# A change to a kernel

A Trainium2 kernel in Tile for eight cores. Each change is traced through the code before it is run; then its result is given, and at the end why.

## The inputs

From the reference program:

~~~python
D_MODEL = 1024
BATCH = 1
SEQ = 512
DEPTH = 1
D_CONV = D_MODEL // 2
CONV_W = 3
D_RWKV = D_MODEL // 2
HEAD_SIZE = 64
N_HEADS = D_RWKV // HEAD_SIZE
DECAY_LORA = 64
ICLR_LORA = 64
GATE_LORA = 128
GN_EPS = 64e-5
D_FF = 2816
RMS_EPS = 1e-6
COLS_A = 3 * D_CONV
COLS_B = 3 * D_RWKV + DECAY_LORA + ICLR_LORA + GATE_LORA
COLS_G = 2 * D_MODEL
COLS_IN = COLS_A + COLS_B + COLS_G
SPLIT_B = [D_RWKV, 2 * D_RWKV, 3 * D_RWKV, 3 * D_RWKV + DECAY_LORA, 3 * D_RWKV + DECAY_LORA + ICLR_LORA]
kernel_name = "hybrid_shortconv_rwkv7_macaron"
_first_inputs = setup_float32
_narrow_inputs = setup_float32
~~~

The reference program's inputs, by name, type and shape, before any split over the cores:

~~~text
x: bfloat16 [1, 512, 1024]
ffn1_norm: bfloat16 [1, 1024]
ffn1_w_gate: bfloat16 [1, 1024, 2816]
ffn1_w_up: bfloat16 [1, 1024, 2816]
ffn1_w_down: bfloat16 [1, 2816, 1024]
mix_norm: bfloat16 [1, 1024]
w_in: bfloat16 [1, 1024, 5376]
conv_w: bfloat16 [1, 3, 512]
w_out_a: bfloat16 [1, 512, 1024]
mu_b: bfloat16 [1, 1792]
w0: bfloat16 [1, 512]
w_decay_up: bfloat16 [1, 64, 512]
a0: bfloat16 [1, 512]
w_iclr_up: bfloat16 [1, 64, 512]
w_gate_up: bfloat16 [1, 128, 512]
k_k: bfloat16 [1, 512]
k_a: bfloat16 [1, 512]
r_k: bfloat16 [1, 8, 64]
ln_x_w: bfloat16 [1, 512]
ln_x_b: bfloat16 [1, 512]
w_out_b: bfloat16 [1, 512, 1024]
w_o: bfloat16 [1, 1024, 1024]
ffn2_norm: bfloat16 [1, 1024]
ffn2_w_gate: bfloat16 [1, 1024, 2816]
ffn2_w_up: bfloat16 [1, 1024, 2816]
ffn2_w_down: bfloat16 [1, 2816, 1024]
final_norm: bfloat16 [1024]
~~~

## The kernel

This version passes the check below. Parts that the changes do not touch are left out, as marked.

~~~python
import numpy as np
import ml_dtypes
import concourse.bass as bass
from concourse import mybir
F32 = mybir.dt.float32
BF = mybir.dt.bfloat16
I32 = mybir.dt.int32
ACT = mybir.ActivationFunctionType
ALU = mybir.AluOpType
C8 = ("core_a", "core_b", "hbm")
GROUPS = [list(range(8))]
T = 512
HW = 256
PW = HW + 4
NH = 2
CC = float(0.5 * np.exp(-0.5) * 64)
ECC = float(np.exp(CC))
ET = mybir.EngineType
EMC = float(np.exp(-CC))
LSC = float(0.5 * np.exp(-0.5))
def input_shard_spec():
    col = (None, None, C8)
    v1 = (None, C8)
    return {
        "ffn1_w_gate": col, "ffn1_w_up": col, "ffn1_w_down": (None, C8, None),
        "ffn2_w_gate": col, "ffn2_w_up": col, "ffn2_w_down": (None, C8, None),
        "mix_norm": v1, "ffn2_norm": v1, "final_norm": (C8,),
        "conv_w": col, "w_out_a": col, "w_out_b": col, "w_o": col,
        "w0": v1, "a0": v1, "k_k": v1, "k_a": v1, "ln_x_w": v1, "ln_x_b": v1,
        "w_decay_up": col, "w_iclr_up": col, "w_gate_up": col,
        "r_k": (None, C8, None),
    }
def consts():
    i = np.arange(128)
    s, t = i[:, None], i[None, :]
    same = lambda b: (s // b) == (t // b)
    mats = [np.eye(128)]
# ... lines 38 to 45 left out
    mats.append(same(8) & (s > t))
    return np.stack(mats, 1).astype(ml_dtypes.bfloat16)
def kernel(tc, ins, outs):
    nc = tc.nc
    out = outs[0]
    V, S, P, G, SP = nc.vector, nc.scalar, nc.tensor, nc.gpsimd, nc.sync
    cdram = nc.inline_tensor(consts(), name="cmats")
    with tc.sbuf_pool(name="w", bufs=1) as wp, \
         tc.sbuf_pool(name="tmp", bufs=2) as tp, \
         tc.sbuf_pool(name="wk", bufs=1) as kp_, \
         tc.psum_pool(name="pa", bufs=2) as pa, \
         tc.psum_pool(name="pb", bufs=4) as pb, \
         tc.psum_pool(name="px", bufs=2) as px:
        def sb(shape, dt, name):
            return wp.tile(shape, dt, name=name)
        xg1 = sb([128, 8, T], BF, "xg1")
        cm = sb([128, 9, 128], BF, "cm")
        prm = sb([128, 32], BF, "prm")
        pf = sb([128, 32], F32, "pf")
        wg = sb([128, 8, 352], BF, "wg")
        wu = sb([128, 8, 352], BF, "wu")
        wd = sb([128, 3, 1024], BF, "wd")
        win = sb([128, 8, 7, 128], BF, "win")
        wab = sb([128, 8, 128], BF, "wab")
        wo = sb([128, 8, 128], BF, "wo")
        wlo = sb([128, 64], BF, "wlo")
        wgu = sb([128, 64], BF, "wgu")
        xown = sb([128, 4, 128], BF, "xown")
        part = {h: sb([128, 8, HW], BF, f"part{h}") for h in range(NH)}
        xin = {h: part[h][:].rearrange("p (a b) f -> p a (b f)", a=2) for h in range(NH)}
        snd = {(s, h): sb([128, PW if s in "1xf" else HW], BF, f"snd{s}{h}") for s in "1ymxf" for h in range(NH)}
        rcv = {(s, h): sb([128, 8, PW if s in "1x" else HW], BF, f"rcv{s}{h}") for s in "1ymx" for h in range(NH)}
        for h in range(NH):
            rcv["f", h] = rcv["1", h]
        a2a = {(s, h): rcv[k, h][:] for s, k in ((1, "y"), (2, "m")) for h in range(NH)}
        pid = SP.partition_id()
        def col(ap):
            return ap.rearrange("(p o) -> p o", o=1)
        def load_x(h):
            SP.dma_start(out=xin[h], in_=ins["x"][0, h * HW:(h + 1) * HW, :].rearrange("(a p) d -> p a d", p=128))
        def load_gu(f, k0, k1):
            for (t_, n) in ((wg, "_w_gate"), (wu, "_w_up")):
                SP.dma_start(out=t_[:, k0:k1, :],
                             in_=ins[f + n][0, k0 * 128:k1 * 128, :].rearrange("(k p) c -> p k c", p=128))
        def load_down(f):
            SP.dma_start(out=wd[:, 0:2, :], in_=ins[f + "_w_down"][0, 0:256, :].rearrange("(k p) c -> p k c", p=128))
            SP.dma_start(out=wd[0:96, 2, :], in_=ins[f + "_w_down"][0, 256:352, :])
        V.memset(prm[:, 8:32], 0.0)
        mub = ins["mu_b"][0]
        smalls = [lambda j=j: SP.dma_start(out=prm[0:64, 8 + j:9 + j], in_=col(mub[bass.ds(pid * 64 + 512 * j, 64)]))
                  for j in range(3)]
        smalls.append(lambda: SP.dma_start(out=prm[:, 11:13], in_=mub[1536:1792].rearrange("(k p) -> p k", p=128)))
        for j, n in enumerate(("w0", "a0", "k_k", "k_a", "ln_x_w", "ln_x_b")):
            smalls.append(lambda j=j, n=n: SP.dma_start(out=prm[0:64, 13 + j:14 + j], in_=col(ins[n][0])))
        smalls.append(lambda: SP.dma_start(out=prm[0:64, 19:20], in_=col(ins["r_k"][0, 0])))
        smalls.append(lambda: SP.dma_start(out=prm[64:128, 20:23], in_=ins["conv_w"][0].rearrange("w c -> c w")))
        smalls.append(lambda: SP.dma_start(out=prm[:, 24:25], in_=col(ins["ffn2_norm"][0])))
        smalls.append(lambda: SP.dma_start(out=prm[:, 25:26], in_=col(ins["final_norm"])))
        smalls.append(lambda: SP.dma_start(out=wlo[0:64, :], in_=ins["w_decay_up"][0]))
        smalls.append(lambda: SP.dma_start(out=wlo[64:128, :], in_=ins["w_iclr_up"][0]))
        smalls.append(lambda: SP.dma_start(out=wgu[:], in_=ins["w_gate_up"][0]))
        def sm_(n):
            for _ in range(n):
                if smalls:
                    smalls.pop(0)()
        SP.dma_start(out=cm[:, 0, :], in_=cdram[:, 0, :])
        load_x(0)
        SP.dma_start(out=prm[:, 0:8], in_=ins["ffn1_norm"][0].rearrange("(k p) -> p k", p=128))
        for (t_, n) in ((wg, "_w_gate"), (wu, "_w_up")):
            for k0 in (0, 4):
                SP.dma_start(out=t_[:, k0:k0 + 4, :],
                             in_=ins["ffn1" + n][0, k0 * 128:k0 * 128 + 512, :].rearrange("(k p) c -> p k c", p=128))
        load_x(1)
        load_down("ffn1")
        SP.dma_start(out=xown[:], in_=ins["x"][0, :, bass.ds(pid * 128, 128)].rearrange("(a p) d -> p a d", p=128))
        SP.dma_start(out=prm[:, 23:24], in_=col(ins["mix_norm"][0]))
        win_s = ins["w_in"][0].rearrange("(k p) c -> p k c", p=128)
        SP.dma_start(out=win[:, :, 3:5, :].rearrange("p k a b -> p k (a b)"), in_=win_s[:, :, 3072:3328])
        sm_(2)
        for j in (1, 0, 2):
            SP.dma_start(out=win[:, :, j, 0:64], in_=win_s[:, :, bass.ds(pid * 64 + 1536 + 512 * j, 64)])
            sm_(2)
            SP.dma_start(out=win[:, :, j, 64:128], in_=win_s[:, :, bass.ds(pid * 64 + 512 * j, 64)])
            sm_(2)
        sm_(8)
        SP.dma_start(out=cm[:, 1:9, :], in_=cdram[:, 1:9, :])
        def load_late():
            for j in range(2):
                SP.dma_start(out=win[:, :, 5 + j, :], in_=win_s[:, :, bass.ds(pid * 128 + 3328 + 1024 * j, 128)])
            SP.dma_start(out=wab[0:64], in_=ins["w_out_b"][0].rearrange("(r p) c -> p r c", p=64))
            SP.dma_start(out=wab[64:128], in_=ins["w_out_a"][0].rearrange("(r p) c -> p r c", p=64))
            SP.dma_start(out=wo[:], in_=ins["w_o"][0].rearrange("(k p) c -> p k c", p=128))
        ident = cm[:, 0, :]
        ones = sb([128, 64], BF, "ones")
        V.memset(ones[:], 1.0)
        onf = sb([128, 128], F32, "onf")
        V.memset(onf[:], 1.0)
        idf = sb([128, 128], F32, "idf")
        V.tensor_copy(idf[:], ident)
        wrm = sb([1, 1], F32, "wrm")
        V.memset(wrm[:], 0.0)
        S.activation(wrm[:], wrm[:], ACT.Exp)
        V.tensor_copy(pf[:, 0:8], prm[:, 0:8])
        pd = sb([128, 16], F32, "pd")
        rkm = sb([64, 64], BF, "rkm")
        dg = sb([128, 5, 2, 128], BF, "dg")
        def params():
            V.tensor_copy(pf[:, 23:24], prm[:, 23:24])
            V.tensor_copy(pf[:, 8:23], prm[:, 8:23])
            V.tensor_copy(pf[:, 24:26], prm[:, 24:26])
            V.tensor_scalar(pd[:, 0:5], pf[:, 8:13], -1.0, 1.0, ALU.mult, ALU.add)
            V.tensor_scalar(pd[:, 5:7], pf[:, 13:15], 0.5, None, ALU.mult)
            V.tensor_scalar(pd[:, 7:8], pf[:, 16:17], -1.0, None, ALU.mult)
            V.tensor_scalar(pd[:, 8:9], pf[:, 16:17], -1.0, 1.0, ALU.mult, ALU.add)
            V.memset(pd[:, 9:10], CC)
            V.memset(pd[:, 10:11], -CC)
            for j in (1, 3, 0, 2, 4):
                G.tensor_scalar(dg[:, j, 0, :], ident, pf[:, 8 + j:9 + j], None, ALU.mult)
                G.tensor_scalar(dg[:, j, 1, :], ident, pd[:, j:j + 1], None, ALU.mult)
            V.tensor_scalar(rkm[:], ones[0:64, :], pf[0:64, 19:20], None, ALU.mult)
        smask = sb([64, HW], F32, "smask")
        V.memset(smask[:], 1.0)
        V.memset(smask[:].rearrange("p (c t) -> p c t", t=64)[:, :, 0:1], 0.0)
        shared_outs = [rcv[k][:] for k in rcv if k[0] != "f"]
        nsem = 2 * NH + 5 * NH
        with tc.collective(replica_groups=GROUPS, shared_outs=shared_outs, sems=nsem) as cc:
            sems = list(cc.sems)
            def rs_(s, h):
                sem = sems.pop()
                inc = cc.remote_dma_broadcast_einops(a2a[s, h], part[h][:], remote_sem=sem,
                                                     rearrange="R p S f -> S p R f")
                cc.wait_inc(sem, inc, acquire=[a2a[s, h]], acquire_for_writing=[part[h][:]])
            def rs_sum(s, h):
                ps = px.tile([128, 512], F32, name="xx")
                for r in range(8):
                    P.matmul(ps[:, 0:HW], lhsT=ident, rhs=a2a[s, h][:, r, :], start=(r == 0), stop=(r == 7))
                return ps[:, 0:HW]
            def ag_(s, h):
                sem = sems.pop()
                inc = cc.remote_dma_broadcast_einops(rcv[s, h][:], snd[s, h][:], remote_sem=sem,
                                                     repeat="R p f -> S p R f")
                cc.wait_inc(sem, inc, acquire=[rcv[s, h][:]])
            def ev(i, o, a):
                if i % 2:
                    V.tensor_copy(o, a)
                else:
                    S.copy(o, a)
            def rsqrt(xs, name, fill=()):
                fill = list(fill)
                def gap():
                    if fill:
                        fill.pop(0)()
                n, w = xs.shape
                def t_(shape, dt, nm):
                    return wp.tile(shape, dt, name=f"{name}_{nm}")
                it = t_([n, w], I32, "i")
                V.tensor_scalar(it[:], xs.bitcast(I32), 1, None, ALU.logical_shift_right)
                hx = t_([n, w], F32, "h")
                V.tensor_scalar(hx[:], xs, -0.5, None, ALU.mult)
                gap()
                y = t_([n, w], I32, "s")
                V.tensor_scalar(y[:], it[:], -1, 0x5F3759DF, ALU.mult, ALU.add)
                y = y[:].bitcast(F32)
                for i in range(2):
                    gap()
                    t = [t_([n, 1], F32, f"t{i}{c}") for c in range(w)]
                    y2 = t_([n, w], F32, f"y{i}")
                    for c in range(w):
                        yc = y[:, c:c + 1]
                        V.scalar_tensor_tensor(t[c][:], yc, hx[:, c:c + 1], yc, ALU.mult, ALU.mult)
                    gap()
                    for c in range(w):
                        V.scalar_tensor_tensor(y2[:, c:c + 1], t[c][:], 1.5, y[:, c:c + 1], ALU.add, ALU.mult)
                    y = y2[:]
                while fill:
                    gap()
                return y
            def spread(rs, n, name):
                ps = px.tile([128, 512], F32, name="xx")
                for a in range(2):
                    bc = tp.tile([128, 128], F32, name="bc")
                    S.activation(bc[:, 0:n], onf[:, 0:n], ACT.Copy, scale=rs[:, a:a + 1])
                    P.matmul(ps[0:n, a * 128:(a + 1) * 128], lhsT=bc[:, 0:n], rhs=idf[:], start=True, stop=True)
                if name is None:
                    return ps[0:n, 0:HW]
                o = wp.tile([n, HW], F32, name=name)
                S.copy(o[:], ps[0:n, 0:HW])
                return o
            MW = (128, 128, 96)
            def ffn(f, s, h, xgf, getrs, gate_first=False):
                hb = sb([128, 3, HW], BF, f"hb{h}")
                pss = [None] * 3
                def mm(m, i, kr):
                    w = (wg, wu)[i]
                    for k in kr:
                        P.matmul(pss[m][i][0:MW[m], 0:HW], lhsT=w[:, k, m * 128:m * 128 + MW[m]], rhs=xgf(k),
                                 start=(k == 0), stop=(k == 7))
                t2s = [None] * 3
                def gate_evac(m):
                    mw = MW[m]
                    rs = getrs()
                    gs = tp.tile([128, HW], F32, name="gs")
                    V.tensor_tensor(gs[0:mw], pss[m][0][0:mw, 0:HW], rs[0:mw], ALU.mult)
                    th = tp.tile([128, HW], F32, name="th")
                    S.activation(th[0:mw], gs[0:mw], ACT.Tanh, scale=0.5)
                    gr = tp.tile([128, HW], F32, name="gr")
                    V.tensor_tensor(gr[0:mw], gs[0:mw], rs[0:mw], ALU.mult)
                    t2s[m] = (th, gr)
                def gates_first(ms=range(3)):
                    for m in ms:
                        pss[m] = [pb.tile([128, 512], F32, name="sm"), None]
                    for kr in ((range(0, 4), range(4, 8)) if gate_first == "half" else (range(8),)):
                        for m in ms:
                            mm(m, 0, kr)
                def up(m):
                    mw = MW[m]
                    if not gate_first:
                        pss[m] = [pa.tile([128, 512], F32, name="gu"), None]
                        mm(m, 0, range(8))
                    if t2s[m] is None:
                        gate_evac(m)
                    pss[m][1] = pa.tile([128, 512], F32, name="gu")
                    mm(m, 1, range(8))
                    th, gr = t2s[m]
                    V.scalar_tensor_tensor(gr[0:mw], th[0:mw], 1.0, gr[0:mw], ALU.add, ALU.mult)
                    V.tensor_tensor(hb[0:mw, m, :], gr[0:mw], pss[m][1][0:mw, 0:HW], ALU.mult)
                def down(j2):
                    one = j2 < 3
                    ps = pa.tile([128, 2, HW], F32, name="gu")
                    pz = ps if one else pa.tile([128, 2, HW], F32, name="gu")
                    for i in range(2):
                        j = 2 * j2 + i
                        for m in range(3):
                            P.matmul((ps, pz)[i][:, i, :], lhsT=wd[0:MW[m], m, j * 128:(j + 1) * 128], rhs=hb[0:MW[m], m, :],
                                     start=(m == 0), stop=(m == 2))
                        if not one:
                            ev(1 - i, part[h][:, j, :], (ps, pz)[i][:, i, :])
                    if one:
                        ev(j2, part[h][:, 2 * j2:2 * j2 + 2, :], ps[:])
                    else:
                        rs_(s, h)
                us = [lambda m=m: up(m) for m in range(3)]
                ds = [lambda j=j: down(j) for j in range(4)]
                gates_first.evac = gate_evac
                return gates_first, us, ds
            def send_x(s, h, xf, gcol):
                t = snd[s, h]
                sq = tp.tile([128, HW], BF, name="sq")
                S.activation(sq[:], xf, ACT.Square)
                V.tensor_scalar(t[:, 0:HW], xf, gcol, None, ALU.mult)
                def second():
                    ps = px.tile([128, 512], F32, name="xx")
                    for a in range(2):
                        P.matmul(ps[:, a:a + 1], lhsT=sq[:, a * 128:(a + 1) * 128], rhs=ones[:, 0:1], start=True, stop=True)
                    V.tensor_copy(t[:, HW:HW + 2], ps[:, 0:2])
                    V.tensor_tensor(t[:, HW + 2:PW], ps[:, 0:2], t[:, HW:HW + 2], ALU.subtract)
                    ag_(s, h)
                return second
            toks = {}
            first = {}
            def recv_tok(s, h, fill=()):
                ss = wp.tile([128, 2], F32, name=f"ssum{s}{h}")
                first[s, h] = V.tensor_reduce(ss[:], rcv[s, h][:, :, HW:PW].rearrange("p r (b a) -> p a r b", b=2),
                                mybir.AxisListType.XY, ALU.add)
                se = wp.tile([128, 2], F32, name=f"sse{s}{h}")
                V.tensor_scalar(se[:], ss[:], 1.0 / 1024, 1e-6, ALU.mult, ALU.add)
                return rsqrt(se[:], f"rt{s}{h}", fill)
            def recv_rs(s, h):
                return spread(recv_tok(s, h), 128, f"rs{s}{h}")
            x0 = sb([128, T], F32, "x0")
            def own_x(h):
                pst = px.tile([128, 512], BF, name="xx")
                for a in range(2):
                    P.transpose(pst[:, a * 128:(a + 1) * 128], xown[:, 2 * h + a, :], ident)
                S.copy(x0[:, h * HW:(h + 1) * HW], pst[:, 0:HW])
            def post(s, h, key, gcol):
                hs = slice(h * HW, (h + 1) * HW)
                V.scalar_tensor_tensor(x0[:, hs], rs_sum(s, h), 0.25, x0[:, hs], ALU.mult, ALU.add)
                return send_x(key, h, x0[:, hs], gcol)
            rsx = {}
            def lazy(key, fn):
                def get():
                    if key not in rsx:
                        rsx[key] = fn()
                    return rsx[key]
                return get
            def xsq(h):
                ssx = wp.tile([128, 2], F32, name=f"ssx{h}")
                for a in range(2):
                    sqx = kp_.tile([128, 1024], BF, name="sqx")
                    S.activation(sqx[:], xin[h][:, a, :], ACT.Square, accum_out=ssx[:, a:a + 1])
                sex = wp.tile([128, 2], F32, name=f"sex{h}")
                return ssx, sex
            def xrs(h, st2):
                ssx, sex = st2
                V.tensor_scalar(sex[:], ssx[:], 1.0 / 1024, 1e-6, ALU.mult, ALU.add)
                return rsqrt(sex[:], f"rt0{h}")
            def xtr(h, k2):
                pst = pb.tile([128, 2, HW], BF, name="sm")
                for i in range(2):
                    for a in range(2):
                        k = 2 * k2 + i
                        P.transpose(pst[:, i, a * 128:(a + 1) * 128], xin[h][:, a, k * 128:(k + 1) * 128], ident)
                for i in range(2):
                    k = 2 * k2 + i
                    o = xg1[:, k, h * HW:(h + 1) * HW]
                    if i == 1 and h == 1:
                        S.activation(o, pst[:, i, :], ACT.Copy, scale=pf[:, k:k + 1])
                    else:
                        V.tensor_scalar(o, pst[:, i, :], pf[:, k:k + 1], None, ALU.mult)
            pbuf = [sb([128, 2 + T], BF, f"pbuf{j}") for j in range(5)]
            cubuf = sb([128, 2 + T], BF, "cubuf")
# ... lines 358 to 362 left out
            st["S"] = zst
            qtzs = [sb([64, 2, 384], BF, f"qtz{h}") for h in range(NH)]
            for t_ in qtzs:
                V.memset(t_[:], 0.0)
            gates = {}
            def win_unit(h, j, pool=None):
                o = 2 + h * HW
                if pool is pb:
                    ps = pb.tile([128, 2, HW], F32, name="sm")
                else:
                    ps = pa.tile([128, 2, HW], F32, name="gu")
                for k in range(8):
                    P.matmul(ps[:, 0, :], lhsT=win[:, k, j, :], rhs=rcv["1", h][:, k, 0:HW], start=(k == 0), stop=(k == 7))
                rs = lazy(("1", h), lambda: spread(toks["1", h], 128, f"rs1{h}"))()
                if j < 5:
                    V.tensor_tensor(pbuf[j][:, o:o + HW], ps[:, 0, :], rs[:], ALU.mult)
                else:
                    gs = tp.tile([128, HW], F32, name="gg")
                    V.tensor_tensor(gs[:], ps[:, 0, :], rs[:], ALU.mult)
                    gt = sb([128, HW], F32, f"gt{j}{h}")
                    S.activation(gt[:], gs[:], ACT.Tanh, scale=0.5)
                    gates[j, h] = gt
            def conv_stage(h):
                o = 2 + h * HW
                u = slice(64, 128)
                G.tensor_tensor(cubuf[u, o:o + HW], pbuf[1][u, o:o + HW], pbuf[2][u, o:o + HW], ALU.mult)
                t = [kp_.tile([128, HW], F32, name=f"cv{w}") for w in range(2)]
                for w in range(3):
                    G.tensor_scalar(t[min(w, 1)][u], cubuf[u, o - 2 + w:o - 2 + w + HW], pf[u, 20 + w:21 + w], None, ALU.mult)
                    if w:
                        G.tensor_tensor(t[0][u], t[0][u], t[1][u], ALU.add)
                G.tensor_tensor(snd["y", h][u, :], t[0][u], pbuf[0][u, o:o + HW], ALU.mult)
            def kt_(shape, dt, name):
                return kp_.tile(shape, dt, name=name)
            def tb(n, name, dt=BF, w=HW):
                return kp_.tile([n, w], dt, name=name)
            def mixp(j, n, h):
                o = 2 + h * HW
                ps = pa.tile([128, 2, HW], F32, name="gu")
                P.matmul(ps[0:n, 0, :], lhsT=dg[0:n, j, 1, 0:n], rhs=pbuf[j][0:n, o:o + HW], start=True, stop=False)
                P.matmul(ps[0:n, 0, :], lhsT=dg[0:n, j, 0, 0:n], rhs=pbuf[j][0:n, o - 1:o - 1 + HW], start=False, stop=True)
                return ps[:, 0, :]
            def mix(j, n, h, name):
                ps = mixp(j, n, h)
                m = kt_([128, HW], BF, f"{name}{h}")
                S.copy(m[0:n], ps[0:n])
                return m
            id64 = cm[0:64, 0, 0:64]
            inv_in, tts_out, bonus_fn = {}, {}, {}
            def both(p, f, g):
                for u in ((f, g) if p[1] == 0 else (g, f)):
                    u()
            def inverse(hs):
                pairs = [(h, a) for h in hs for a in range(2)]
                NM = {(h, a): inv_in[h][0][a] for h, a in pairs}
                NO = {(h, a): inv_in[h][1][a] for h, a in pairs}
                q1, q2, tt, y1 = {}, {}, {}, {}
                for p in pairs:
                    n = f"{p[0]}{p[1]}"
                    ps = pb.tile([128, 2, 128], F32, name="sm")
                    P.matmul(ps[:, 0], lhsT=NM[p][:, 1, :], rhs=NM[p][:, 0, :], start=True, stop=True)
                    P.matmul(ps[:, 1], lhsT=NM[p][:, 0, :], rhs=NM[p][:, 1, :], start=True, stop=True)
                    q1[p] = kt_([128, 2, 2, 128], BF, f"q1{n}")
                    V.tensor_tensor(q1[p][:, :, 1, :], NM[p][:], cm[:, 0:1, :].broadcast_to([128, 2, 128]), ALU.add)
                    S.copy(q1[p][:, :, 0, :], ps[:])
                yield
                for p in pairs:
                    n = f"{p[0]}{p[1]}"
                    ps = pb.tile([128, 2, 2, 128], F32, name="sm")
# ... lines 432 to 434 left out
                    both(p, lambda: S.copy(q2[p][:, :, 0, :], ps[:, :, 0, :]),
                         lambda: V.tensor_tensor(q2[p][:, :, 1, :], ps[:, :, 1, :], q1[p][:, :, 1, :], ALU.add))
                yield
                for p in pairs:
                    n = f"{p[0]}{p[1]}"
                    ps = pb.tile([128, 2, 128], F32, name="sm")
                    P.matmul(ps[:, 0], lhsT=q2[p][:, 1, 0, :], rhs=q2[p][:, 0, 1, :], start=True, stop=True)
                    P.matmul(ps[:, 1], lhsT=ident, rhs=q2[p][:, 1, 1, :], start=True, stop=False)
                    P.matmul(ps[:, 1], lhsT=q2[p][:, 0, 0, :], rhs=q2[p][:, 1, 1, :], start=False, stop=True)
                    tt[p] = kt_([128, 2, 128], BF, f"tn{n}1")
                    both(p, lambda: S.copy(tt[p][:, 1, :], ps[:, 1]),
                         lambda: V.tensor_tensor(tt[p][:, 0, :], ps[:, 0], q2[p][:, 0, 1, :], ALU.add))
                for j in range(3):
                    yield
                    for i, p in enumerate(pairs):
                        ps = pb.tile([128, 512], F32, name="sm")
                        P.matmul(ps[:, 0:128], lhsT=NO[p][:, j, :], rhs=tt[p][:, 0, :], start=True, stop=True)
                        y1[p] = kt_([128, 128], BF, f"y1{p[0]}{p[1]}")
                        if i % 2 == 0:
                            S.copy(y1[p][:], ps[:, 0:128])
                        else:
                            V.tensor_copy(y1[p][:], ps[:, 0:128])
                    yield
                    for i, p in enumerate(pairs):
                        t, y = tt[p], y1[p]
                        ps = pb.tile([128, 2, 128], F32, name="sm")
# ... lines 461 to 478 left out
            def wkv(h):
                L = slice(0, 64)
# ... lines 481 to 491 left out
                nps = px.tile([128, 512], F32, name="xx")
                for a in range(2):
                    P.matmul(nps[:, a:a + 1], lhsT=ksq[:, a * 128:(a + 1) * 128], rhs=ones[0:64, 0:1], start=True, stop=True)
                kse = wp.tile([128, 2], F32, name=f"kse{h}")
# ... lines 496 to 500 left out
                zps = pb.tile([128, 512], F32, name="sm")
                P.matmul(zps[0:64, 0:HW], lhsT=wlo[0:64, :], rhs=th[:], start=True, stop=True)
                aps = pb.tile([128, 512], F32, name="sm")
# ... lines 504 to 527 left out
                AR = kt_([64, 2, 2, 128], BF, f"AR{h}")
# ... lines 529 to 547 left out
                for a in range(2):
                    sc = pb.tile([128, 4, 128], F32, name="sm")
                    nn = pb.tile([128, 512], F32, name="sm")
# ... lines 551 to 553 left out
                    NM = kt_([128, 2, 128], BF, f"NM{a}{h}")
                    V.tensor_tensor(NM[:, 0, :], nn[:, 0:128], cm[:, 8, :], ALU.mult)
                    V.tensor_tensor(NM[:, 1, :], sc[:, 0, :], cm[:, 4, :], ALU.mult)
                    ES = kt_([128, 4, 128], BF, f"ES{a}{h}")
# ... lines 558 to 563 left out
                for a in range(2):
                    NO = kt_([128, 3, 128], BF, f"NO{a}{h}")
# ... lines 566 to 573 left out
                tps = pa.tile([128, 2, 4, 64], BF, name="gu")
# ... lines 575 to 582 left out
                def bonus0():
                    rk = kt_([64, HW], BF, f"rk{h}")
                    G.tensor_tensor(rk[:], r_[L], kp[:], ALU.mult)
                    gg = mixp(4, 128, h)
                    gt = tb(128, "gth")
                    S.activation(gt[:], gg, ACT.Tanh, scale=0.5)
                    sg = kt_([128, HW], BF, f"sg{h}")
                    G.tensor_scalar(sg[:], gt[:], 0.5, 0.5, ALU.mult, ALU.add)
                    return rk, sg
                def bonus1(rk, sg):
                    bg = pa.tile([128, 2, HW], F32, name="gu")
                    P.matmul(bg[0:64, 0, :], lhsT=rkm[:], rhs=rk[:], start=True, stop=True)
                    P.matmul(bg[0:64, 1, :], lhsT=wgu[:], rhs=sg[:], start=True, stop=True)
                    bv = tb(64, "bv", F32)
                    V.tensor_tensor(bv[:], bg[0:64, 0, :], v_[L], ALU.mult)
                    A1 = kt_([64, HW], F32, f"A1{h}")
                    S.activation(A1[:], bg[0:64, 1, :], ACT.Copy, scale=pf[L, 17:18])
                    B1 = kt_([64, HW], F32, f"B1{h}")
                    V.scalar_tensor_tensor(B1[:], bv[:], pf[L, 18:19], bg[0:64, 1, :], ALU.add, ALU.mult)
                    AB[h] = (A1, B1)
                bonus_fn[h] = (bonus0, bonus1)
                yield
                aps = pa.tile([128, 2, HW], F32, name="gu")
# ... lines 606 to 610 left out
                wxp = [pb.tile([128, 512], F32, name="sm") for _ in range(2)]
# ... lines 612 to 620 left out
                gps = [(pa, px)[h].tile([128, 512], F32, name=("gu", "xx")[h]) for _ in range(2)]
# ... lines 622 to 630 left out
                hps = [pb.tile([128, 512], F32, name="sm") for _ in range(2)]
# ... lines 632 to 642 left out
                for ci in range(4):
# ... lines 644 to 647 left out
                    sps = pb.tile([128, 512], F32, name="sm")
# ... lines 649 to 652 left out
                    if ci == 0:
                        qps = pa.tile([128, 2, HW], F32, name="gu")
# ... lines 655 to 662 left out
                for a in range(2):
                    yps = pb.tile([128, 512], F32, name="sm")
# ... lines 665 to 669 left out
                    bs = wp.tile([128, 6], F32, name=f"bs{h}{a}")
                    V.bn_stats(bs[:], yps[:, 0:64])
                    ba = wp.tile([128, 2], F32, name=f"ba{h}{a}")
# ... lines 673 to 676 left out
            def gnorm(h):
                rstd = rsqrt(gve[:, 2 * h:2 * h + 2], f"rstd{h}")
                ytok = kt_([128, 2, 64], BF, f"ytok{h}")
                for a in range(2):
                    V.tensor_scalar(ytok[:, a, :], ygn[h, a][0][:, 0:64], ygn[h, a][1][:, 0:1], rstd[:, a:a + 1],
                                    ALU.subtract, ALU.mult)
                def fin():
                    pst = pa.tile([128, 512], BF, name="gu")
                    for a in range(2):
                        P.transpose(pst[0:64, a * 128:(a + 1) * 128], ytok[:, a, :], ident)
                    yy = tb(64, "yy", F32)
                    V.tensor_tensor(yy[:], pst[0:64, 0:HW], AB[h][0][:], ALU.mult)
                    V.tensor_tensor(snd["y", h][0:64, :], yy[:], AB[h][1][:], ALU.add)
                    ag_("y", h)
                return fin
            def warm(n):
                ps = px.tile([128, 512], F32, name="xx")
                for _ in range(n):
                    P.matmul(ps[:], lhsT=ident, rhs=cm[:, 1:5, :], start=True, stop=True)
            def gate_gen(h, j):
                ps = px.tile([128, 512], F32, name="xx")
# ... lines 698 to 703 left out
                def fin():
                    S.activation(gs[:], gs[:], ACT.Tanh, scale=0.5)
                    gates[j, h] = gs
                gth.append(fin)
                yield
            def out1(h):
                ya = pb.tile([128, 512], F32, name="sm")
                yb = pb.tile([128, 512], F32, name="sm")
                for r in range(8):
                    P.matmul(yb[:, 0:HW], lhsT=wab[0:64, r, :], rhs=rcv["y", h][0:64, r, :], start=(r == 0), stop=(r == 7))
                    P.matmul(ya[:, 0:HW], lhsT=wab[64:128, r, :], rhs=rcv["y", h][64:128, r, :], start=(r == 0), stop=(r == 7))
                m1 = tp.tile([128, HW], F32, name="m1")
                V.scalar_tensor_tensor(m1[:], gates[5, h][:], 1.0, ya[:, 0:HW], ALU.add, ALU.mult)
                m2 = tp.tile([128, HW], F32, name="m2")
                V.scalar_tensor_tensor(m2[:], gates[6, h][:], 1.0, yb[:, 0:HW], ALU.add, ALU.mult)
                V.tensor_tensor(snd["m", h][:], m1[:], m2[:], ALU.add)
                ag_("m", h)
            def out2(h):
                ps = pa.tile([128, 2, HW], F32, name="gu")
                for k in range(8):
                    P.matmul(ps[:, 0, :], lhsT=wo[:, k, :], rhs=rcv["m", h][:, k, :], start=(k == 0), stop=(k == 7))
                hs = slice(h * HW, (h + 1) * HW)
                V.scalar_tensor_tensor(x0[:, hs], ps[:, 0, :], 0.5, x0[:, hs], ALU.mult, ALU.add)
                return send_x("x", h, x0[:, hs], pf[:, 24:25])
            def final_tr(h):
                ps = []
                for a in range(2):
                    cs = slice(a * 128, (a + 1) * 128)
                    for i in range(2):
                        pst = (pb, px)[i].tile([128, 512], BF, name=("sm", "xx")[i])
                        for k in range(4):
                            P.transpose(pst[:, k * 128:(k + 1) * 128], rcv["f", h][:, 4 * i + k, cs], ident)
                        ps.append(pst)
                return ps
            def final_out(h, ps):
                for a in range(2):
                    t0 = h * HW + a * 128
                    for i in range(2):
                        of = win[:, 4 * h + 2 * a + i, 0:4, :].rearrange("p a b -> p (a b)")
                        if i == 0:
                            S.activation(of, ps[2 * a + i][:], ACT.Copy, scale=toks["f", h][:, a:a + 1])
                        else:
                            V.tensor_scalar(of, ps[2 * a + i][:], toks["f", h][:, a:a + 1], None, ALU.mult)
                        SP.dma_start(out=out[0, t0:t0 + 128, i * 512:i * 512 + 512], in_=of)
            bonus_units = {}
            def conv_unit(h):
                conv_stage(h)
            def step(g, *more):
                try:
                    l = next(g)
                except StopIteration:
                    return False
                for f in (l or ()):
                    f()
                return True
            def chain_(*gens):
                for g in gens:
                    yield from g
            def schedule():
# ... lines 763 to 785 left out
                params()
                pA = post(1, 0, "1", pf[:, 23:24])
                gfB((2,))
                uB[0]()
# ... lines 790 to 794 left out
                dB[1]()
                toks["1", 0] = recv_tok("1", 0)
                with tc.issue_after(first["1", 0].ins):
                    dB[2]()
                    dB[3]()
                win_unit(0, 1, pb)
                win_unit(0, 3, pb)
                win_unit(0, 0, pb)
                A = wkv(0)
                step(A)
                pB = post(1, 1, "1", pf[:, 23:24])
                win_unit(0, 2)
                step(A)
                pB()
                win_unit(0, 4)
                for t_ in (win[0:1, 0, 5:7, 0], wab[0:1, 0, 0:2], wab[64:65, 0, 0:2], wo[0:1, 0, 0:1], wg[0:1, 0, 0:1], wu[0:1, 0, 0:1], wd[0:1, 0, 0:1]):
                    G.tensor_copy(t_, snd["1", 1][0:t_.shape[0], 0:1] if len(t_.shape) > 1 and t_.shape[1] == 1 else snd["1", 1][0:1, 0:2])
                load_late()
                load_gu("ffn2", 0, 8)
                load_down("ffn2")
                step(A)
                step(A)
                toks["1", 1] = recv_tok("1", 1)
                with tc.issue_after(first["1", 1].ins):
                    step(A)
                win_unit(1, 1)
                step(A)
                win_unit(1, 3)
                B = wkv(1)
# ... lines 824 to 839 left out
                I = inverse([0, 1])
                ga = chain_(gate_gen(0, 5), gate_gen(0, 6))
                gb = chain_(gate_gen(1, 5), gate_gen(1, 6))
                def gs_(g, n):
                    for _ in range(n):
                        step(g)
                step(I)
                bonus_fn[0][1](*b0)
                for _ in range(3):
                    step(I)
                    gs_(ga, 3)
                step(A)
                step(B)
                for _ in range(3):
                    step(I)
                    gs_(ga, 2)
                step(I)
                gs_(ga, 3)
                while step(I):
                    pass
                step(A)
                step(B)
                step(A)
                step(B)
                conv_stage(1)
                step(A)
                step(A)
                bonus_fn[1][1](*b1)
                step(A)
                step(A)
                step(A)
                step(B)
                step(A)
                step(A)
                fA = gnorm(0)
                step(B)
                with tc.issue_after(qt_ins[1].ins):
                    gth.pop(0)()
                    gth.pop(0)()
                step(B)
                step(B)
                while step(B):
                    pass
                gs_(gb, 6)
                fA()
                gs_(gb, 12)
                fB = gnorm(1)
                fB()
                gth.pop(0)()
                gth.pop(0)()
                lz = [lazy(("x", h), lambda h=h: spread(toks["x", h], 128, f"rsx{h}")) for h in range(NH)]
                gfA2, uA2, dA2 = ffn("ffn2", 2, 0, lambda k: rcv["x", 0][:, k, 0:HW], lz[0], gate_first=True)
                gfB2, uB2, dB2 = ffn("ffn2", 2, 1, lambda k: rcv["x", 1][:, k, 0:HW], lz[1], gate_first=True)
                out1(0)
                out1(1)
                warm(5)
                x0s = out2(0)
                x0s()
                x1s = out2(1)
                x1s()
                warm(6)
                toks["x", 0] = recv_tok("x", 0)
                gfA2((0, 1))
                lz[0]()
                gfA2((2,))
                toks["x", 1] = recv_tok("x", 1)
                with tc.issue_after(first["x", 1].ins):
                    uA2[0]()
                    uA2[1]()
                    gfB2((0,))
                    lz[1]()
                    uA2[2]()
                    gfB2((1, 2))
                    gfB2.evac(0)
                    for d in dA2:
                        d()
                    uB2[0]()
                    uB2[1]()
                    uB2[2]()
                pf0 = post(2, 0, "f", pf[:, 25:26])
                dB2[0]()
                pf0()
                dB2[1]()
                dB2[2]()
                dB2[3]()
                warm(4)
                post(2, 1, "f", pf[:, 25:26])()
                p0 = final_tr(0)
                toks["f", 0] = recv_tok("f", 0)
                final_out(0, p0)
                toks["f", 1] = recv_tok("f", 1)
                p1 = final_tr(1)
                final_out(1, p1)
            with tc.manual_schedule(engines={ET.PE, ET.Pool}):
                schedule()
~~~

## The check

Each version is built for the chip and then run in the instruction-level simulator with its race detector on. The run must end, and the outputs must be finite and agree with the reference within bounds. A version can fail by a data race, a semaphore race, a deadlock, NaN or inf, wrong values, a read of memory that it has not written, or a refusal by the build. The simulator fills memory that was never written with NaN and refuses most reads of bytes that still belong to an earlier tile. Tile gives a tile its slot at its first write; tiles of one tag take their slots in the order in which the code first writes them, while other ready work may be reordered; a deadlock over slots is found when the kernel is built.

## Change 1, to the kernel above

~~~diff
--- before.py
+++ after.py
@@ -167,7 +167,7 @@
         V.memset(smask[:], 1.0)
         V.memset(smask[:].rearrange("p (c t) -> p c t", t=64)[:, :, 0:1], 0.0)
         shared_outs = [rcv[k][:] for k in rcv if k[0] != "f"]
-        nsem = 2 * NH + 5 * NH
+        nsem = 2 * NH + 5 * NH + 2
         with tc.collective(replica_groups=GROUPS, shared_outs=shared_outs, sems=nsem) as cc:
             sems = list(cc.sems)
             def rs_(s, h):
@@ -271,8 +271,9 @@
                     V.tensor_tensor(hb[0:mw, m, :], gr[0:mw], pss[m][1][0:mw, 0:HW], ALU.mult)
                 def down(j2):
                     one = j2 < 3
-                    ps = pa.tile([128, 2, HW], F32, name="gu")
-                    pz = ps if one else pa.tile([128, 2, HW], F32, name="gu")
+                    ps = pz = pa.tile([128, 2, HW], F32, name="gu") if one else None
+                    if not one:
+                        ps, pz = (px.tile([128, 2, HW], F32, name="xx") for _ in range(2))
                     for i in range(2):
                         j = 2 * j2 + i
                         for m in range(3):
@@ -284,6 +285,26 @@
                         ev(j2, part[h][:, 2 * j2:2 * j2 + 2, :], ps[:])
                     else:
                         rs_(s, h)
+                def down_q(q, jj, split):
+                    if split:
+                        pss2 = [px.tile([128, 2, HW], F32, name="xx") for _ in range(2)]
+                    else:
+                        pss2 = [pa.tile([128, 2, HW], F32, name="gu")] * 2
+                    pv = [p_[:].rearrange("p a (b t) -> p (a b) t", t=128) for p_ in pss2]
+                    for i in range(4):
+                        j = 4 * jj + i
+                        for m in range(3):
+                            P.matmul(pv[i // 2][:, i, :], lhsT=wd[0:MW[m], m, j * 128:(j + 1) * 128],
+                                     rhs=hb[0:MW[m], m, q * 128:q * 128 + 128], start=(m == 0), stop=(m == 2))
+                        if split and i % 2:
+                            ev(i // 2, partq[q][:, j - 1:j + 1, :], pv[i // 2][:, i - 1:i + 1, :])
+                    if not split:
+                        ev(q + jj, partq[q][:, 4 * jj:4 * jj + 4, :], pv[0])
+                    if jj == 1:
+                        sem = sems.pop()
+                        inc = cc.remote_dma_broadcast_einops(rcvq[q], partq[q], remote_sem=sem, rearrange="R p S f -> S p R f")
+                        cc.wait_inc(sem, inc, acquire=[rcvq[q]], acquire_for_writing=[partq[q]])
+                gates_first.down_q = down_q
                 us = [lambda m=m: up(m) for m in range(3)]
                 ds = [lambda j=j: down(j) for j in range(4)]
                 gates_first.evac = gate_evac
@@ -297,22 +318,63 @@
                     ps = px.tile([128, 512], F32, name="xx")
                     for a in range(2):
                         P.matmul(ps[:, a:a + 1], lhsT=sq[:, a * 128:(a + 1) * 128], rhs=ones[:, 0:1], start=True, stop=True)
-                    V.tensor_copy(t[:, HW:HW + 2], ps[:, 0:2])
-                    V.tensor_tensor(t[:, HW + 2:PW], ps[:, 0:2], t[:, HW:HW + 2], ALU.subtract)
+                    V.tensor_copy(t[:].bitcast(F32)[:, HW // 2:PW // 2], ps[:, 0:2])
                     ag_(s, h)
                 return second
+            x0 = sb([128, T], F32, "x0")
+            flat3 = lambda t, n: t[:].rearrange("p r f -> p (r f)")[:, 0:2 * n]
+            partq = [flat3(part[1], 1024)[:, q * 1024:q * 1024 + 1024].rearrange("p (r f) -> p r f", r=8) for q in range(2)]
+            rcvq = [flat3(rcv["m", 1], 1024)[:, q * 1024:q * 1024 + 1024].rearrange("p (r f) -> p r f", r=8) for q in range(2)]
+            sndq = [snd["f", 1][:, q * 130:q * 130 + 130] for q in range(2)]
+            sndqf = [snd["f", 1][:].bitcast(F32)[:, q * 65:q * 65 + 65] for q in range(2)]
+            agq = [flat3(rcv["f", 1], 1040)[:, q * 1040:q * 1040 + 1040].rearrange("p (r f) -> p r f", r=8) for q in range(2)]
+            agqf = [rcv["f", 1][:].bitcast(F32).rearrange("p r f -> p (r f)")[:, q * 520:q * 520 + 520].rearrange("p (r f) -> p r f", r=8)
+                    for q in range(2)]
+            def post_q(q, gcol):
+                ps = px.tile([128, 512], F32, name="xx")
+                for r in range(8):
+                    P.matmul(ps[:, 0:128], lhsT=ident, rhs=rcvq[q][:, r, :], start=(r == 0), stop=(r == 7))
+                xs = x0[:, HW + q * 128:HW + q * 128 + 128]
+                V.scalar_tensor_tensor(xs, ps[:, 0:128], 0.25, xs, ALU.mult, ALU.add)
+                sq = tp.tile([128, 128], BF, name="sqq")
+                S.activation(sq[:], xs, ACT.Square)
+                V.tensor_scalar(sndq[q][:, 0:128], xs, gcol, None, ALU.mult)
+                def second():
+                    ps = px.tile([128, 512], F32, name="xx")
+                    P.matmul(ps[:, 0:1], lhsT=sq[:], rhs=ones[:, 0:1], start=True, stop=True)
+                    V.tensor_copy(sndqf[q][:, 64:65], ps[:, 0:1])
+                    sem = sems.pop()
+                    inc = cc.remote_dma_broadcast_einops(agq[q], sndq[q], remote_sem=sem, repeat="R p f -> S p R f")
+                    cc.wait_inc(sem, inc, acquire=[agq[q]])
+                return second
+            def final_q(q):
+                ss = wp.tile([128, 1], F32, name=f"ssq{q}")
+                V.tensor_reduce(ss[:], agqf[q][:, :, 64:65].rearrange("p r a -> p a r"), mybir.AxisListType.X, ALU.add)
+                se = wp.tile([128, 1], F32, name=f"seq{q}")
+                V.tensor_scalar(se[:], ss[:], 1.0 / 1024, 1e-6, ALU.mult, ALU.add)
+                rs = rsqrt(se[:], f"rtq{q}")
+                t0 = HW + q * 128
+                for i in range(2):
+                    pst = (pb, px)[i].tile([128, 512], BF, name=("sm", "xx")[i])
+                    for k in range(4):
+                        P.transpose(pst[:, k * 128:(k + 1) * 128], agq[q][:, 4 * i + k, 0:128], ident)
+                    of = win[:, 4 + 2 * q + i, 0:4, :].rearrange("p a b -> p (a b)")
+                    if i == 0:
+                        S.activation(of, pst[:], ACT.Copy, scale=rs[:, 0:1])
+                    else:
+                        V.tensor_scalar(of, pst[:], rs[:, 0:1], None, ALU.mult)
+                    SP.dma_start(out=out[0, t0:t0 + 128, i * 512:i * 512 + 512], in_=of)
             toks = {}
             first = {}
             def recv_tok(s, h, fill=()):
                 ss = wp.tile([128, 2], F32, name=f"ssum{s}{h}")
-                first[s, h] = V.tensor_reduce(ss[:], rcv[s, h][:, :, HW:PW].rearrange("p r (b a) -> p a r b", b=2),
-                                mybir.AxisListType.XY, ALU.add)
+                first[s, h] = V.tensor_reduce(ss[:], rcv[s, h][:].bitcast(F32)[:, :, HW // 2:PW // 2].rearrange("p r a -> p a r"),
+                                mybir.AxisListType.X, ALU.add)
                 se = wp.tile([128, 2], F32, name=f"sse{s}{h}")
                 V.tensor_scalar(se[:], ss[:], 1.0 / 1024, 1e-6, ALU.mult, ALU.add)
                 return rsqrt(se[:], f"rt{s}{h}", fill)
             def recv_rs(s, h):
                 return spread(recv_tok(s, h), 128, f"rs{s}{h}")
-            x0 = sb([128, T], F32, "x0")
             def own_x(h):
                 pst = px.tile([128, 512], BF, name="xx")
                 for a in range(2):
@@ -880,9 +942,9 @@
                 step(B)
                 while step(B):
                     pass
-                gs_(gb, 6)
+                gs_(gb, 4)
                 fA()
-                gs_(gb, 12)
+                gs_(gb, 14)
                 fB = gnorm(1)
                 fB()
                 gth.pop(0)()
@@ -891,13 +953,13 @@
                 gfA2, uA2, dA2 = ffn("ffn2", 2, 0, lambda k: rcv["x", 0][:, k, 0:HW], lz[0], gate_first=True)
                 gfB2, uB2, dB2 = ffn("ffn2", 2, 1, lambda k: rcv["x", 1][:, k, 0:HW], lz[1], gate_first=True)
                 out1(0)
+                warm(7)
                 out1(1)
-                warm(5)
                 x0s = out2(0)
                 x0s()
                 x1s = out2(1)
                 x1s()
-                warm(6)
+                warm(2)
                 toks["x", 0] = recv_tok("x", 0)
                 gfA2((0, 1))
                 lz[0]()
@@ -917,18 +979,20 @@
                     uB2[1]()
                     uB2[2]()
                 pf0 = post(2, 0, "f", pf[:, 25:26])
-                dB2[0]()
+                gfB2.down_q(0, 0, False)
                 pf0()
-                dB2[1]()
-                dB2[2]()
-                dB2[3]()
-                warm(4)
-                post(2, 1, "f", pf[:, 25:26])()
-                p0 = final_tr(0)
+                gfB2.down_q(0, 1, False)
+                gfB2.down_q(1, 0, False)
+                gfB2.down_q(1, 1, True)
+                p0 = post_q(0, pf[:, 25:26])
+                warm(2)
+                p0()
+                p1 = post_q(1, pf[:, 25:26])
+                pst0 = final_tr(0)
+                p1()
                 toks["f", 0] = recv_tok("f", 0)
-                final_out(0, p0)
-                toks["f", 1] = recv_tok("f", 1)
-                p1 = final_tr(1)
-                final_out(1, p1)
+                final_out(0, pst0)
+                final_q(0)
+                final_q(1)
             with tc.manual_schedule(engines={ET.PE, ET.Pool}):
                 schedule()
~~~

### Trace

1. Hunks in order.
 - `nsem` goes from 14 to 16.
 - `down` takes two `px`/"xx" banks for `j2 == 3` instead of two `pa`/"gu" banks, in both FFNs.
 - New `down_q`: quarter-width down projection into `partq[q]`, a semaphore and a send into `rcvq[q]`.
 - `send_x` and `recv_tok` carry the square sums as two fp32 values, not as two bf16 hi/lo pairs.
 - New views over `part[1]`, `rcv["m",1]`, `snd["f",1]`, `rcv["f",1]`; new `post_q` and `final_q`; `x0` is created earlier.
 - `gs_(gb, 6)`/`12` becomes 4/14, and the `warm` counts move.
 - The tail runs half 1 as two quarters.

2. Semaphores: do the pops fit? Scatter phases take (1,0), (1,1), (2,0) = 3. `down_q` pops only at `jj == 1`, so q=0 and q=1 take 2. `ag_` serves "1", "y", "m", "x" twice each and "f" once = 9, and `post_q` pops 2. The total is 16, and `nsem` is 4 + 10 + 2 = 16. Each transfer has its own semaphore, so no wait shares increments.

3. View sizes. `part[1]` and `rcv["m",1]` hold 8×256 = 2048 bf16 values; quarters are 0:1024 and 1024:2048, each 8×128. `rcv["f",1]` is `rcv["1",1]`, 8×260 = 2080; quarters are 0:1040 and 1040:2080, each 8×130. The fp32 view has 1040 values; q*520 gives 8×65, so column 64 is bf16 columns 128 and 129. `sndq[1]` starts at bf16 130, byte 260, a multiple of 4, and `sndqf[1]` starts at fp32 65, also byte 260. The views agree and are element-aligned.

4. Is every sent byte written? In `post_q`, `sndq[q][:, 0:128]` is written by `V.tensor_scalar`, and `sndqf[q][:, 64:65]` fills columns 128 and 129. All 130 are covered. In `send_x`, fp32 columns 128:130 are bf16 256:260, completing 260. `partq`: q=0, jj=0 writes rows 0:4, jj=1 rows 4:8; q=1, jj=1 split writes rows 4:6 (i=1) and 6:8 (i=3). All eight rows exist before each send.

5. The fp32 reduction. `recv_tok` reads `[128,8,2]` as `[128,2,8]`, reducing X into `[128,2]`. `final_q` reads `[128,1,8]` into `[128,1]`. Each sums eight core partials per token; `rsqrt` then sees widths 2 and 1. The arithmetic is more exact than before.
 A remaining question: the low half of an fp32 sum, read as bf16, may have a NaN bit pattern. The transfer moves bytes without a cast, and all compute reads of these bytes use the fp32 view. Whether the simulator inspects a copy's bf16 elements is not in the printed lines; the Trainium skill does not say. This stays a small risk.

6. PSUM contents in `down_q`. One bank holds 4×128 fp32. For i=0 the chain is m=0,1,2; for i=1 `start=True` clears the bank's bits. Does that harm columns 0:128? The PSUM page of the Trainium skill states that clearing touches bits, not data, and group 0 is already finished. i=3 is the same. In the split form i=0,1 use the first bank and i=2,3 the second, so `S.copy` evacuates one while PE writes the other. Without split, evacuation follows all twelve matmuls.

7. The "xx" slots, two of them, in the tail. `post(2,0)` X1→A, `pf0` X2→B, split `down_q` X3→A and X4→B, `post_q(0)` X5→A, `warm(2)` X6→B, `p0` X7→A, `post_q(1)` X8→B. Then `final_tr(0)` X9→A and X10→B, and `p1()` X11→A.
 X9 and X10 are held until `final_out(0, pst0)`, which stands after `p1()`. Is this a cycle? PE is in code order, so X11's matmul waits for the `V.tensor_scalar` of `final_out` that reads X9. That read needs `toks["f", 0]`, which is Vector work on `rcv["f", 0]`, whose gather was sent in `pf0()`, earlier. It needs no PE instruction after X11. The only fixed engines are `{ET.PE, ET.Pool}`, so Vector may run `final_out` ahead of `p1`'s copy, which is not ready. No first write of an "xx" tile is overtaken. PE stalls there, but the wait resolves.

8. After X11, `final_q(0)` and `final_q(1)` take one "sm" and one "xx" each; "sm" has four slots, two used by `final_tr(0)`. X12→B waits for `final_out`'s second Vector read; X13→A waits for `p1`'s copy. If the collective's sends and waits also keep code order, f0, q0, q1, agq0, agq1 each depend only on earlier ones, on every core.

9. `down(3)` on "xx" in both FFNs: the two banks are each written and then copied by `ev` at once. In FFN2 `dA2` follows `lz[1]()`, whose `spread` ends in `S.copy(o[:], ...)`. For FFN1 part of the neighbourhood is left out; the printed "xx" users there evacuate their own bank with no later PE dependence.

10. Remote overwrites. `rcvq` lands in `rcv["m",1]`, read by `out2(1)`. A sender reaches `down_q` only after `hb1`, which needs `rcv["x",1]` from every core, and each core sends that after its `out2(1)`. The chain orders them. `agq` overwrites `rcv["1",1]`, read by `win_unit(1, ..)`, `recv_tok("1",1)` and `gate_gen(1, ..)`; all lie upstream of the receiver's "m" and "x" sends, which the sender needed. `part[1]` is free: its send in `rs_(1,1)` has arrived on every core before this core's `rcv["1",1]` is complete, and FFN2's `hb1` comes after that. Quarter 1's writes to `part[1]` and `snd["f",1]` are disjoint from quarter 0's in-flight reads.

11. Gate steps: 4 + 14 = 18, equal to 6 + 12. Between them `fA()` takes only a "gu" tile, so an "xx" tile held across yields in the partly hidden `gate_gen` is not contended. Output staging `win[:, 4 + 2 * q + i, 0:4, :]` gives 4..7, disjoint from `final_out(0)`'s 0..3. New SBUF tiles are small: `sqq` is 2×256 bytes, and the rest are 32-byte statistics.

12. Weighing. No certain fault appears. The riskiest access is X11 in `p1()`, closed by `final_out(0, pst0)` depending on nothing later on PE and by Vector being outside `engines={ET.PE, ET.Pool}`. Next is the fp32 payload travelling as bf16, closed by both ends using the fp32 view, save for an unprinted check on copies. The forecast is a pass.

Verdict before the run: it passes the check (chance of passing: 73 in 100).

### Result

The version produced NaN or inf.

~~~text
concourse.bass_interp.WorkerFailure: Worker process crashed during simulation: 2 (exit code 1), 6 (exit code 1), 7 (exit code 1), 8 (exit code 1)
Worker 2 raised bass_rust.NonfiniteError: snd10_127 has 1 nan elements, 0.0030048076923076925%
(The other workers' errors are in this exception's `raised`, and on stderr.)
~~~

## Trying a fix

Step 5 named this risk. `snd10_127` is `snd["1", 0]`: 128 × 260 bf16 values are 33280, and one of them is the printed 0.0030048 percent. The low halves of fp32 sums are the likely NaN. The check does inspect bf16 elements. `sndqf` repeats the slip; bf16 high and residual parts keep every element finite.

~~~diff
--- before.py
+++ after.py
@@ -319,5 +319,6 @@
                     for a in range(2):
                         P.matmul(ps[:, a:a + 1], lhsT=sq[:, a * 128:(a + 1) * 128], rhs=ones[:, 0:1], start=True, stop=True)
-                    V.tensor_copy(t[:].bitcast(F32)[:, HW // 2:PW // 2], ps[:, 0:2])
+                    V.tensor_copy(t[:, HW:HW + 2], ps[:, 0:2])
+                    V.tensor_tensor(t[:, HW + 2:PW], ps[:, 0:2], t[:, HW:HW + 2], ALU.subtract)
                     ag_(s, h)
                 return second
@@ -327,8 +328,5 @@
             rcvq = [flat3(rcv["m", 1], 1024)[:, q * 1024:q * 1024 + 1024].rearrange("p (r f) -> p r f", r=8) for q in range(2)]
             sndq = [snd["f", 1][:, q * 130:q * 130 + 130] for q in range(2)]
-            sndqf = [snd["f", 1][:].bitcast(F32)[:, q * 65:q * 65 + 65] for q in range(2)]
             agq = [flat3(rcv["f", 1], 1040)[:, q * 1040:q * 1040 + 1040].rearrange("p (r f) -> p r f", r=8) for q in range(2)]
-            agqf = [rcv["f", 1][:].bitcast(F32).rearrange("p r f -> p (r f)")[:, q * 520:q * 520 + 520].rearrange("p (r f) -> p r f", r=8)
-                    for q in range(2)]
             def post_q(q, gcol):
                 ps = px.tile([128, 512], F32, name="xx")
@@ -343,5 +341,6 @@
                     ps = px.tile([128, 512], F32, name="xx")
                     P.matmul(ps[:, 0:1], lhsT=sq[:], rhs=ones[:, 0:1], start=True, stop=True)
-                    V.tensor_copy(sndqf[q][:, 64:65], ps[:, 0:1])
+                    V.tensor_copy(sndq[q][:, 128:129], ps[:, 0:1])
+                    V.tensor_tensor(sndq[q][:, 129:130], ps[:, 0:1], sndq[q][:, 128:129], ALU.subtract)
                     sem = sems.pop()
                     inc = cc.remote_dma_broadcast_einops(agq[q], sndq[q], remote_sem=sem, repeat="R p f -> S p R f")
@@ -350,5 +349,6 @@
             def final_q(q):
                 ss = wp.tile([128, 1], F32, name=f"ssq{q}")
-                V.tensor_reduce(ss[:], agqf[q][:, :, 64:65].rearrange("p r a -> p a r"), mybir.AxisListType.X, ALU.add)
+                V.tensor_reduce(ss[:], agq[q][:, :, 128:130].rearrange("p r (b a) -> p a r b", b=2),
+                                mybir.AxisListType.XY, ALU.add)
                 se = wp.tile([128, 1], F32, name=f"seq{q}")
                 V.tensor_scalar(se[:], ss[:], 1.0 / 1024, 1e-6, ALU.mult, ALU.add)
@@ -369,6 +369,6 @@
             def recv_tok(s, h, fill=()):
                 ss = wp.tile([128, 2], F32, name=f"ssum{s}{h}")
-                first[s, h] = V.tensor_reduce(ss[:], rcv[s, h][:].bitcast(F32)[:, :, HW // 2:PW // 2].rearrange("p r a -> p a r"),
-                                mybir.AxisListType.X, ALU.add)
+                first[s, h] = V.tensor_reduce(ss[:], rcv[s, h][:, :, HW:PW].rearrange("p r (b a) -> p a r b", b=2),
+                                mybir.AxisListType.XY, ALU.add)
                 se = wp.tile([128, 2], F32, name=f"sse{s}{h}")
                 V.tensor_scalar(se[:], ss[:], 1.0 / 1024, 1e-6, ALU.mult, ALU.add)
~~~

Each sum now travels as a rounded bf16 value and its bf16 residual, both finite, and the receivers add all 16 values per token. The full-width code is the form that passed before; the quarter form fills the same columns 128 and 129, so sizes, tiles and the 16 semaphores stay. The reduction over a dimension of size one is new. The larger risk is a fault in the quarter tail, which the stopped run may never have reached. A pass is likely. Chance of passing: 82 in 100.

The patched version passed the check.

The pass bears out that the packed fp32 sums were the only fault the check meets, and the quarter tail ran too; the patched version was not run on a chip. The patch cures the fault by keeping each sent element finite, and gives up the fp32 payload. No run tested its quarter hunks alone. The forecast's "The reduction over a dimension of size one is new" is false: the dimension of size one, `a`, is kept and not reduced in either form, and the view of `agqf[q][:, :, 64:65]` already had it. Only the `XY` form, over `r` and `b`, is new there.

## Why change 1 failed

The deciding rule comes from the message: the simulator tests elements of this `BF` tile for finiteness as bf16. The runs do not tell whether it goes by the tile's dtype or by that of the view handed to the send.

A low half is mantissa bits. It is NaN or inf if its bits 14 to 7 are all ones, and inf in 1 of 128 such patterns. Before the change, the rounded value and its residual were stored as bf16 numbers, so no raw mantissa bits stood in the tile.

The Trainium skill's DMA page has a cast where source and destination dtypes differ or the destination is float32r, and here both are bf16. On a chip the copy would move the bytes unchanged and the fp32 view would read correct sums; only the checker objects.

The trace in hindsight. Step 5 asked the right question, that "the low half of an fp32 sum, read as bf16, may have a NaN bit pattern", then left it as "a small risk" without a count. `ps[:, 0:2]` over 128 partitions gives 256 low halves per core in each half-width gather, and a quarter's `ps[:, 0:1]` gives 128. With roughly uniform low bits each is NaN or inf at about 1 in 256, so over eight cores and several gathers such a pattern somewhere is nearly certain.

Step 12 ranked X11 as the riskiest access, though the patched version leaves it as it was and passes. It then said the payload was "closed by both ends using the fp32 view, save for an unprinted check on copies"; that exception was the fault. The store and the reduction use that view; both operands of the send, `rcv[s, h][:]` and `snd[s, h][:]`, do not. Step 3 checked alignment of `sndqf` and `agqf` but not that `post_q` sends `agq[q], sndq[q]`.

Step 8's condition that waits keep code order is unneeded: `cc.wait_inc` by default executes nothing and holds no engine. The trace's count of 16 semaphores recounts correctly.

To carry over. When fp32 values are packed into a bf16 tile through a bitcast, check the dtype of the tile and of the view handed to every transfer, and count how many low halves cross it: at about 1 in 256 each, a finiteness check on bf16 elements will soon meet a NaN pattern.
